# A change to a kernel

A Trainium2 kernel in Tile. Each change is traced through the code before it is run; then its result is given, and at the end why.

## The inputs

From the reference program:

~~~python
D_MODEL = 1024
BATCH = 1
SEQ = 1024
DEPTH = 1
ATTN_HEAD_DIM = 64
ATTN_HEADS = D_MODEL // ATTN_HEAD_DIM
ATTN_KV_HEADS = ATTN_HEADS // 4
ATTN_GROUP = ATTN_HEADS // ATTN_KV_HEADS
WINDOW = 128
MLSTM_HEADS = 8
MLSTM_V_DIM = D_MODEL // MLSTM_HEADS
MLSTM_QK_DIM = MLSTM_V_DIM // 2
MLSTM_CHUNK = 64
CONV_WIDTH = 4
GATE_SOFTCAP = 15.0
D_FF = ((8 * D_MODEL // 3 + 127) // 128) * 128
FFN_RESIDUAL_WEIGHT = 0.5
NORM_EPS = 1e-6
SZ_AQ = ATTN_HEADS * ATTN_HEAD_DIM
SZ_AK = ATTN_KV_HEADS * ATTN_HEAD_DIM
SZ_AV = ATTN_KV_HEADS * ATTN_HEAD_DIM
SZ_MQ = MLSTM_HEADS * MLSTM_QK_DIM
SZ_MK = MLSTM_HEADS * MLSTM_QK_DIM
SZ_MV = MLSTM_HEADS * MLSTM_V_DIM
SZ_MO = MLSTM_HEADS * MLSTM_V_DIM
SZ_MI = MLSTM_HEADS
SZ_MF = MLSTM_HEADS
SZ_GATES = 2 * D_MODEL
F_OFFSET = SPLIT_POINTS[7]
IN_WIDTH = SPLIT_POINTS[8] + SZ_GATES
kernel_name = "hybrid_swa_mlstm_macaron_block"
_drawn_inputs = setup_inputs
def setup_inputs(seed: int = 0) -> dict:
    key = jax.random.key(seed)
    ks = jax.random.split(key, 24)
    f32 = jnp.float32
    def dense(k, fan_in, fan_out):
        return jax.random.normal(k, (DEPTH, fan_in, fan_out), f32) * fan_in ** -0.5
    def gain(k, shape):
        return 1.0 + 0.05 * jax.random.normal(k, shape, f32)
    b_in = 0.02 * jax.random.normal(ks[7], (DEPTH, IN_WIDTH), f32)
    f_bias = jnp.linspace(3.0, 6.0, MLSTM_HEADS, dtype=f32)
    b_in = b_in.at[:, F_OFFSET:F_OFFSET + SZ_MF].add(f_bias)
    return {
        "x": jax.random.normal(ks[0], (BATCH, SEQ, D_MODEL), f32),
        "ffn1_norm": gain(ks[1], (DEPTH, D_MODEL)),
        "ffn1_w_gate": dense(ks[2], D_MODEL, D_FF),
        "ffn1_w_up": dense(ks[3], D_MODEL, D_FF),
        "ffn1_w_down": dense(ks[4], D_FF, D_MODEL),
        "mix_norm": gain(ks[5], (DEPTH, D_MODEL)),
        "w_in": dense(ks[6], D_MODEL, IN_WIDTH),
        "b_in": b_in,
        "attn_sinks": 0.5 * jax.random.normal(ks[8], (DEPTH, ATTN_HEADS), f32),
        "mlstm_conv": jax.random.normal(ks[9], (DEPTH, CONV_WIDTH, SZ_MQ + SZ_MK), f32) * CONV_WIDTH ** -0.5,
        "mlstm_head_norm": gain(ks[10], (DEPTH, MLSTM_HEADS, MLSTM_V_DIM)),
        "w_proj_attn": dense(ks[11], SZ_AQ, D_MODEL),
        "w_proj_mlstm": dense(ks[12], SZ_MV, D_MODEL),
        "w_out": dense(ks[13], D_MODEL, D_MODEL),
        "ffn2_norm": gain(ks[14], (DEPTH, D_MODEL)),
        "ffn2_w_gate": dense(ks[15], D_MODEL, D_FF),
        "ffn2_w_up": dense(ks[16], D_MODEL, D_FF),
        "ffn2_w_down": dense(ks[17], D_FF, D_MODEL),
        "final_norm": gain(ks[18], (D_MODEL,)),
    }
def setup_inputs(seed=0):
    import zlib
    import numpy as np
    out = dict(_drawn_inputs(seed))
    spreads = {}
    factors = {'attn_sinks': 23.659, 'mlstm_head_norm': 4.208, 'ffn2_norm': 3.009}
    for name, (base, spread) in spreads.items():
        noise = np.random.default_rng([zlib.crc32(name.encode()), seed]).standard_normal(out[name].shape)
        drawn = base * np.exp(spread * noise) if base else spread * noise
        out[name] = __import__('jax').numpy.asarray(drawn.astype(out[name].dtype))
    for name, factor in factors.items():
        out[name] = (out[name] * factor).astype(out[name].dtype)
    return out
~~~

## The kernel

This version passes the check below. Parts that the changes do not touch are left out, as marked.

~~~python
from contextlib import ExitStack
import numpy as np
import concourse.bacc as bacc
import concourse.bass as bass
import concourse.tile as tile
from concourse import mybir
from concourse._compat import with_exitstack
from concourse.bass_utils import run_bass_kernel_spmd
F32 = mybir.dt.float32
R32 = mybir.dt.float32r
AF = mybir.ActivationFunctionType
OP = mybir.AluOpType
AX = mybir.AxisListType
PSUM = bass.MemoryType.PSUM
D = 1024
KT = D // 128
# ... lines 17 to 26 stand in the diff
AV_K = (slice(0, 3), slice(3, 6), slice(6, 8))
ATT_US = 1.4
BUB = 2
# ... lines 30 to 36 stand in the diff
T_AQ, T_AK, T_MQ, T_MK, T_MO, T_G = 0, 8, 10, 14, 18, 26
class Weights:
    def __init__(self, nc, pool):
        self.nc, self.pool = nc, pool
# ... lines 41 to 48 stand in the diff
            v = raw[:, :a * b].rearrange("p (a b) -> p a b", b=b)
            self.nc.sync.dma_start(v, src)
# ... lines 51 to 57 stand in the diff
            a, b = v.shape[1:]
            hi = self.pool.tile([128, UNIT], R32, name="whi", bufs=4)
            hv = hi[:, :a * b].rearrange("p (a b) -> p a b", b=b)
            self.nc.scalar.activation(hv, v, AF.Copy)
# ... lines 62 to 68 stand in the diff
            a, b = v.shape[1:]
            lo = self.pool.tile([128, UNIT], R32, name="wlo", bufs=4)
            lv = lo[:, :a * b].rearrange("p (a b) -> p a b", b=b)
            (self.nc.gpsimd if self.on_pool else self.nc.vector).tensor_sub(lv, v, hv.bitcast(F32))
            self.parts[self.whole] = (hv, lv)
            self.whole += 1
# ... lines 75 to 102 stand in the diff
        self.next += 1
        self.split_to(i + ahead)
        self.hi_to(i + 1 + ahead)
        return self.parts.pop(i)
@with_exitstack
def layer(ctx, tc, I, out):
    nc = tc.nc
    ctx.enter_context(tc.manual_schedule())
    consts = ctx.enter_context(tc.tile_pool(name="consts", bufs=1))
    slots = ctx.enter_context(tc.tile_pool(name="slots", bufs=1))
    wpool = ctx.enter_context(tc.tile_pool(name="wpool", bufs=1))
# ... lines 114 to 129 stand in the diff
        for k in range(2):
            W.plan.append((("mv", t, k), I["wmv"][t, k]))
    def plan_mix():
        for k in range(3):
            W.plan.append((("av", k), I["wav"][:, AV_K[k]]))
# ... lines 135 to 141 left out
        for d in range(KT):
            W.plan.append((("pa", d), I["wpa"][d]))
# ... lines 144 to 150 left out
            if t < 2:
                plan_tile(T_MQ + t + 2), plan_tile(T_MK + t + 2), plan_mv(t + 2)
        for w in ("pm", "wo"):
            for d in range(KT):
                W.plan.append(((w, d), I["w" + w][d]))
# ... lines 156 to 161 stand in the diff
    gains = const("gains", [128, 4, KT])
    nc.scalar.dma_start(gains, I["gains"])
    mean = const("mean", [128, 2])
    nc.vector.memset(mean, 1.0 / D)
    mhalf = const("mhalf", [128, 8])
# ... lines 167 to 172 left out
    xd = dram.tile([2, 128, KT, HS], F32, name="xd")
    late = {}
    def late_consts(pool):
        t = pool.tile([128, HS], F32, name="nsq", bufs=nbufs(pool))
        j0, j1 = t[:, :256], t[:, 256:]
        nc.gpsimd.iota(j0, pattern=[[1, 256]], base=0, channel_multiplier=-1, allow_small_or_imprecise_dtypes=True)
        def cc(name, shape, dt=F32):
            return const(name, [128] + shape, dt)
        binf = cc("binf", [NF])
        nc.scalar.dma_start(binf, I["binf"])
        bav = cc("bav", [272])
        nc.scalar.dma_start(bav, bass.AP(tensor=I["bav"].tensor, offset=I["bav"].offset, ap=[[0, 128], [1, 272]]))
        sink = cc("sink", [16])
        nc.scalar.dma_start(sink, bass.AP(tensor=I["sinks"].tensor, offset=I["sinks"].offset, ap=[[0, 128], [1, 16]]))
        conv = cc("conv", [8, 4])
        nc.scalar.dma_start(conv, I["conv"])
        hgain = cc("hgain", [8])
        nc.scalar.dma_start(hgain, I["hgain"])
        bhalf = cc("bhalf", [NF])
        nc.vector.tensor_scalar(bhalf, binf, 0.5, None, op0=OP.mult)
        identr = cc("identr", [128], R32)
        amask = cc("amask", [2, 256])
        lmask = cc("lmask", [128], R32)
        selr = cc("selr", [8], R32)
        self_ = cc("self", [8])
        nc.vector.tensor_copy(identr, ident)
        nc.vector.tensor_scalar(lmask, j0[:, :128], 0.0, NEG, op0=OP.is_lt, op1=OP.mult)
        nc.vector.tensor_scalar(j1, j0, 0.0, None, op0=OP.is_gt)
        nc.vector.scalar_tensor_tensor(j1, j0, 128.0, j1, op0=OP.is_le, op1=OP.mult)
        nc.vector.tensor_scalar(amask[:, 0], j1, -1.0, -NEG, op0=OP.add, op1=OP.mult)
# ... lines 203 to 208 left out
        psel = cc("psel", [4, 2, 64], R32)
# ... lines 210 to 213 left out
        nc.vector.tensor_reduce(gmask, ident[:, :32].rearrange("p (c h) -> p c h", c=4), axis=AX.X, op=OP.add)
        nc.vector.tensor_add(gsel, ident[:, 0:8], ident[:, 8:16])
        for q in range(2, 4):
            nc.vector.tensor_add(gsel, gsel, ident[:, 8 * q:8 * q + 8])
        nc.vector.tensor_copy(gselT, ident[:, None, 0:8].to_broadcast([128, 4, 8]))
        kh = dram.tile([128, 4, 2, 128], F32, name="kh")
# ... lines 220 to 226 stand in the diff
    def pump():
        for g in list(bg):
            try:
                next(g)
            except StopIteration:
                bg.remove(g)
    def drain():
        while bg:
            pump()
    def stats(pool, acc, x, first, eng=nc.vector):
        sq = pool.tile([128, HS], F32, name="nsq", bufs=nbufs(pool))[:, :x.shape[-1]]
        nc.scalar.activation(acc if first else sq, x, AF.Square)
        if not first:
            eng.tensor_add(acc, acc, sq)
    def rstd_of(pool, psum, acc, n=4):
        ps = psum.tile([128, n, 2], F32, name="mm")
        for b in range(n):
            for j, a in enumerate(acc):
                nc.tensor.matmul(ps[:, b], a[:, 128 * b:128 * b + 128], mean, start=j == 0, stop=j == len(acc) - 1)
        v = pool.tile([128, 4], F32, name="nv", bufs=1)[:, :n]
        nc.vector.tensor_scalar(v, ps[:, :, 0], EPS, None, op0=OP.add)
        nc.gpsimd.tensor_tensor(v, v, mhalf[:, :n], op=OP.pow)
        yield
        yield
# ... lines 251 to 257 stand in the diff
        for _ in range(wait):
            yield
        for r in rstd_of(pool, psum, [acc]):
# ... lines 261 to 273 stand in the diff
        for _ in range(3):
            yield
        for r in rstd_of(pool, psum, [acc]):
            yield
        prev = None
        for k in range(KT + 1):
            if k < KT:
                t = pool.tile([128, HS], F32, name="nsq", bufs=nbufs(pool))
                nc.vector.scalar_tensor_tensor(t, xs(k), gains[:, which, k:k + 1], r, op0=OP.mult, op1=OP.mult)
                nc.scalar.activation(H[:, k, 0], t, AF.Copy)
            if prev is not None:
                nc.gpsimd.tensor_sub(H[:, k - 1, 1], prev, H[:, k - 1, 0].bitcast(F32))
            prev = t
            yield
    def slot(i, shape, dt=R32):
        return slots.tile([128] + shape, dt, name=f"s{i}")
    def mm3(ps, hi, lo, xh, xl, first, last):
# ... lines 291 to 443 stand in the diff
        late[n] for n in ("binf", "bav", "sink", "conv", "hgain", "bhalf", "identr", "amask", "lmask", "selr", "psel",
                          "gmask", "gsel", "gselT", "kh", "vh"))
    c2 = ExitStack()
    pool = c2.enter_context(tc.tile_pool(name="mix", bufs=1, reuse_waits="tile"))
    psum = c2.enter_context(tc.tile_pool(name="psm", bufs=3, space=PSUM, reuse_waits="tile"))
    def mc(name, shape, dt=F32):
        return pool.tile([128] + shape, dt, name=name)
# ... lines 451 to 453 left out
    C = mc("C", [4, 2, 130])
    nc.gpsimd.memset(C, 0.0)
    GR = mc("GR", [HS], R32)
# ... lines 457 to 461 left out
    def gemm(key, src, ev):
        hi, lo = W.get(key)
        ps = psum.tile([128, HS], F32, name="mm")
        for k in range(KT):
            mm3(ps, hi[:, k], lo[:, k], src[:, k, 0], src[:, k, 1], k == 0, k == KT - 1)
            if k == 3:
                W.mid()
            if k in (1, 3, 5):
                yield 1.3
        later = ev(ps)
        yield 1.3
        if later:
            deferred.append(later)
    deferred = []
    def mix(hf, sH, sO, sQ, H, m0):
        queue = []
        state = {"cur": None, "debt": 0.0}
        def step():
            if state["cur"] is None:
                if not queue:
                    return None
                key, g = queue.pop(0)
                state["cur"] = (key, g)
            try:
                t = next(state["cur"][1])
                while t and deferred:
                    deferred.pop(0)()
                pump()
                return t
            except StopIteration:
                done.add(state["cur"][0])
                state["cur"] = None
                return 0.0
        done = set()
        def fill(us):
            state["debt"] += us
            while state["debt"] > 0:
                t = step()
                if t is None:
# ... lines 501 to 503 left out
        def ensure(*keys):
            for key in keys:
# ... lines 506 to 509 left out
        def add(key, g):
# ... lines 511 to 541 left out
        def av_task():
            parts = [W.get(("av", k), ahead=2 if k < 2 else 1) for k in range(3)]
            pb = {}
            for b in range(4):
                ks = [(b, k) for k in range(KT)]
                if b == 0:
                    ks = [(c, k) for q in AV_K for c in range(2) for k in range(q.start, q.stop)]
                if b == 1:
                    ks = []
                for c, k in ks:
                    if k == 0:
                        pb[c] = psum.tile([128, 272], F32, name="mm")
                    ps = pb[c]
                    hi, lo = parts[k // 3]
                    hi, lo = hi[:, k % 3], lo[:, k % 3]
# ... lines 557 to 570 left out
        def mv_task(t, V):
# ... lines 572 to 574 left out
            parts = [W.get(("mv", t, k)) for k in range(2)]
            nc.gpsimd.memset(V[:, :, :, 128:], 1.0)
            for b in range(4):
                ps = psum.tile([128, 256], F32, name="mm")
                for k in range(KT):
                    hi, lo = parts[k // 4]
                    hi, lo = hi[:, k % 4], lo[:, k % 4]
# ... lines 582 to 589 left out
        def ev_conv(kind, t, dst):
# ... lines 591 to 593 left out
            def ev(ps):
# ... lines 595 to 601 left out
                def later():
                    th = z[:, :HS]
# ... lines 604 to 607 left out
        def gating(xp):
# ... lines 609 to 615 left out
            ti, tf, u, s, s2, L, a, M, wi, wk, cum, em, nM, t0 = (row(i) for i in range(14))
# ... lines 617 to 688 left out
        def attn_rounds(xp, ap, blocks, gate, Ob):
            st = {}
            def scores(i):
# ... lines 692 to 694 left out
                for j in range(4):
                    q = QS[:, s, j, 128 * n:128 * n + 128]
                    nc.tensor.matmul(ps[:, j], q, K[:, s, 0, 128 * n:128 * n + 256], start=j % 2 == 0, stop=False,
                                     skip_group_check=True)
                    nc.tensor.matmul(ps[:, j], q, K[:, s, 1, 128 * n:128 * n + 256], start=False, stop=j % 2 == 1,
                                     skip_group_check=True)
# ... lines 701 to 720 left out
            def scale(i):
# ... lines 722 to 772 left out
            for i in range(N + 4):
                def at(k, *fs):
# ... lines 775 to 838 left out
        def lm_state(xp, lp, t):
# ... lines 840 to 846 left out
            sq = lp.tile([128, HS], F32, name="hr", bufs=1)[:, :128]
            for c in range(4):
                first = hf == 0 and c == 0
                last = hf == 1 and c == 3
# ... lines 851 to 857 left out
                for h in range(2):
                    nc.tensor.matmul(pn[:, h], Wt[:, h, c], V[:, c, h], start=first and h == 0, stop=h == 1,
                                     skip_group_check=True)
# ... lines 861 to 874 left out
            dn = y[:, :, :, 128]
# ... lines 876 to 962 left out
        with ExitStack() as cl:
            xp = cl.enter_context(tc.tile_pool(name=f"psl{hf}", bufs=5, space=PSUM, reuse_waits="tile"))
            lp = cl.enter_context(tc.tile_pool(name=f"lst{hf}", bufs=1, reuse_waits="tile"))
# ... lines 966 to 971 left out
            def run(*gens):
                gens = list(gens)
                while gens:
                    for g in list(gens):
                        try:
                            next(g)
# ... lines 978 to 980 left out
            def add_mo(t):
                for hd in (2 * t, 2 * t + 1):
                    add(("mo", hd), gemm(("in", T_MO + hd), H,
# ... lines 984 to 987 left out
            for t in range(4):
                if t < 3:
                    add_mo(t + 1)
                for j in G1_FILL[t]:
                    add(("g1", j), gemm(("in", T_G + 8 + j), H,
                                        lambda ps, j=j: ev_tanh(T_G + 8 + j, mg[0][:, 8 + j])(ps)))
                gens = [lm_state(xp, lp, t)]
                if t < 3:
                    gens.append(lm_weights(xp, lp, t + 1))
                run(*gens)
            ensure(*[("g1", j) for j in range(8)])
        MG = slot(sH, [KT, 2, HS])
        def ev_pm(d):
            def ev(ps):
                t = mg[0][:, 8 + d]
                nc.vector.scalar_tensor_tensor(t, t, 1.0, ps, op0=OP.add, op1=OP.mult)
                nc.vector.scalar_tensor_tensor(t, t, 0.5, m0[:, d], op0=OP.mult, op1=OP.add)
                nc.scalar.activation(MG[:, d, 0], t, AF.Copy)
                nc.vector.tensor_sub(MG[:, d, 1], t, MG[:, d, 0].bitcast(F32))
            return ev
        for d in range(KT):
            add(("pm", d), gemm(("pm", d), HM, ev_pm(d)))
# ... lines 1010 to 1012 left out
    with ExitStack() as c3:
        op = c3.enter_context(tc.tile_pool(name="res", bufs=1, reuse_waits="tile"))
        two.append(op)
        xb = pool.tile([128, KT, HS], F32, name="m0", bufs=1)
        for k in range(KT):
            nc.sync.dma_start(xb[:, k], xd[1, :, k])
        Hcur = slot(1, [KT, 2, HS])
        bg.append(norm(op, psum, lambda k: xb[:, k], 1, Hcur))
        xr = {}
        def xload(d):
            if d < KT:
                xr[d] = op.tile([128, HS], F32, name="xr", bufs=2)
                nc.sync.dma_start(xr[d], xd[0, :, d])
        def ev_res(d):
            def ev(ps):
                nc.vector.scalar_tensor_tensor(xr[d], ps, 0.5, xr[d], op0=OP.mult, op1=OP.add)
                nc.sync.dma_start(xd[0, :, d], xr[d])
            return ev
        xload(0)
        for d in range(KT):
            xload(d + 1)
            for _ in gemm(("wo", d), MG, ev_res(d)):
                pump()
        drain()
    m0 = pool.tile([128, KT, HS], F32, name="m0", bufs=1)
    MG = mix(1, 1, 0, 2, Hcur, m0)
# ... lines 1039 to 1071 stand in the diff
        for _ in range(0 if p == end else 2):
# ... lines 1073 to 1096 stand in the diff
            stats(pool, fa[h][:, own], x, d == 0)
            fa[p] = [fa[h][:, own]]
        if h == 1:
# ... lines 1100 to 1106 stand in the diff
    r = {}
    r["x"] = c(i["x"][0].T.reshape(KT, 128, 2, HS).transpose(2, 1, 0, 3))
    for n in (1, 2):
        g = i[f"ffn{n}_w_gate"][0].reshape(KT, 128, FT, 128)
        u = i[f"ffn{n}_w_up"][0].reshape(KT, 128, FT, 128)
        r[f"gu{n}"] = c(np.stack([g, u], 0).transpose(3, 2, 0, 1, 4))
        r[f"dn{n}"] = c(i[f"ffn{n}_w_down"][0].reshape(FT, 128, KT, 128).transpose(2, 1, 0, 3))
    def per_part(v):
        return c(v.reshape(-1, 128).T)
    r["gains"] = c(np.stack([per_part(v) for v in (i["ffn1_norm"][0], i["mix_norm"][0], i["ffn2_norm"][0],
                                                   i["final_norm"])], 1))
    w, b = i["w_in"][0], i["b_in"][0]
    at = np.cumsum([0, 1024, 256, 256, 512, 512, 1024, 1024, 8, 8, 2048])
    part = {n: slice(at[j], at[j + 1]) for j, n in enumerate(("aq", "ak", "av", "mq", "mk", "mv", "mo", "mi", "mf", "g"))}
    heads = [(2 * p + s) * 4 + j for p in range(2) for j in range(4) for s in range(2)]
    perm = np.concatenate([np.arange(64) + 64 * h for h in heads])
    fcols = np.concatenate([at[0] + perm] + [np.arange(part[n].start, part[n].stop) for n in ("ak", "mq", "mk", "mo", "g")])
    r["win"] = c(w[:, fcols].reshape(KT, 128, NF, 128).transpose(2, 1, 0, 3))
    r["binf"] = per_part(b[fcols])
    tcols = np.concatenate([np.arange(part[n].start, part[n].stop) for n in ("av", "mi", "mf")])
    r["wav"] = c(w[:, tcols].reshape(KT, 128, 272).transpose(1, 0, 2))
    r["bav"] = c(b[tcols])
    r["wmv"] = c(w[:, part["mv"]].reshape(2, 4, 128, 4, 256).transpose(3, 0, 2, 1, 4))
    r["bmv"] = c(b[part["mv"]])
# ... lines 1131 to 1136 left out
def kernel(**inputs):
    arrays = _lay_out({n: np.asarray(v) for n, v in inputs.items()})
    nc = bacc.Bacc("TRN2", target_bir_lowering=False, num_devices=1)
    I = {n: nc.dram_tensor(n, a.shape, mybir.dt.from_np(a.dtype), kind="ExternalInput").ap() for n, a in arrays.items()}
    out = nc.dram_tensor("out_0_dram", (2, 128, KT, HS), F32, kind="ExternalOutput").ap()
    with tile.TileContext(nc) as tc:
        layer(tc, I, out)
    r = run_bass_kernel_spmd(nc, [arrays], core_ids=[0])
    y = np.asarray(r.results[0]["out_0_dram"])
    return np.ascontiguousarray(y.transpose(2, 1, 0, 3).reshape(D, S).T.reshape(1, S, D))
~~~

## The check

Each version is built for the chip and then run in the instruction-level simulator with its race detector on. The run must end, and the outputs must be finite and agree with the reference within bounds. A version can fail by a data race, a semaphore race, a deadlock, NaN or inf, wrong values, a read of memory that it has not written, or a refusal by the build. The simulator fills memory that was never written with NaN and refuses most reads of bytes that still belong to an earlier tile. Tile gives a tile its slot at its first write; tiles of one tag take their slots in the order in which the code first writes them, while other ready work may be reordered; a deadlock over slots is found when the kernel is built. The race detector takes semaphore waits and drains, with what follows from them, as order. Queue order serves between TensorE's matmuls and transposes, except in the row-tile case below; on another engine it does not order a compute instruction's write after an earlier compute instruction's read, whatever the distance. It also counts as data races, when nothing orders them, two engines on one PSUM bank and 32-partition quadrant, reads included; two matmuls from different row tiles of one tiling mode into one bank and quadrant; and two Pool instructions in which different Q7 cores both read or both write the same 16 partitions, the cores being counted from each operand's start partition. A wait on an engine's compute instruction covers its earlier compute instructions. Most reads of SBUF or PSUM bytes last written under another tensor's name are refused, padding included.

## Change 1, to the kernel above

~~~diff
--- before.py
+++ after.py
@@ -17,10 +17,13 @@
 S = 1024
 HS = S // 2
 FT = 2816 // 128
-GROUPS = (6, 6, 5, 5)
+CHUNK = 4
 HALVES = ((0, HS), (HS, HS))
 QUARTERS = ((HS, HS // 2), (HS + HS // 2, HS // 2))
 UNIT = D
+CHUNKS = [(0, FT % CHUNK)] + [(f, CHUNK) for f in range(FT % CHUNK, FT, CHUNK)]
+RING = 24
+PRODUCTS = (1, 2, 6, 7, 4, 5, 3)
 EPS = 1e-6
 NEG = -1e30
 NF = 42
@@ -30,7 +33,7 @@
 GATE_US = 3.9
 GATE_N = 4
 WARM = 3
-SHIFT = 3
+SHIFT = 12
 LM_US = 2.0
 G1_FILL = (range(0, 1), range(1, 3), range(3, 5), range(5, 8))
 ATT_FILL = (range(0, 4), range(4, 8))
@@ -41,8 +44,10 @@
         self.plan, self.raw, self.parts = [], {}, {}
         self.loaded = self.split = self.whole = self.next = 0
         self.on_pool = False
+        self.limit = None
     def load_to(self, n):
-        while self.loaded < min(n, len(self.plan)):
+        n = min(n, len(self.plan) if self.limit is None else self.limit)
+        while self.loaded < n:
             key, src = self.plan[self.loaded]
             a, b = src.shape[1:]
             raw = self.pool.tile([128, UNIT], F32, name="wraw", bufs=2)
@@ -51,7 +56,7 @@
             self.raw[self.loaded] = v
             self.loaded += 1
     def hi_to(self, n):
-        n = min(n, len(self.plan))
+        n = min(n, len(self.plan) if self.limit is None else self.limit)
         self.load_to(n)
         while self.split < n:
             v = self.raw.pop(self.split)
@@ -62,7 +67,7 @@
             self.parts[self.split] = (hv, v)
             self.split += 1
     def split_to(self, n):
-        n = min(n, len(self.plan))
+        n = min(n, len(self.plan) if self.limit is None else self.limit)
         self.hi_to(n)
         while self.whole < n:
             hv, v = self.parts[self.whole]
@@ -75,28 +80,6 @@
             self.load_to(self.whole + 2)
     def mid(self):
         self.split_to(self.split)
-    def start(self, n, between):
-        tiles = []
-        for key, src in self.plan[:n]:
-            raw = self.pool.tile([128, UNIT], F32, name="wraw", bufs=2)
-            hi = self.pool.tile([128, UNIT], R32, name="whi", bufs=4)
-            lo = self.pool.tile([128, UNIT], R32, name="wlo", bufs=4)
-            a, b = src.shape[1:]
-            tiles.append([t.rearrange("p (a b) -> p a b", b=b) for t in (raw, hi, lo)] + [src, a // 2])
-        for part in range(2):
-            for raw, hi, lo, src, m in tiles:
-                s = slice(m * part, m * part + m)
-                self.nc.sync.dma_start(raw[:, s], src[:, s])
-            between[part]()
-        for part in range(2):
-            for raw, hi, lo, src, m in tiles:
-                s = slice(m * part, m * part + m)
-                self.nc.scalar.activation(hi[:, s], raw[:, s], AF.Copy)
-                self.nc.vector.tensor_sub(lo[:, s], raw[:, s], hi[:, s].bitcast(F32))
-            between[2 + part]()
-        for i, (raw, hi, lo, src, m) in enumerate(tiles):
-            self.parts[i] = (hi, lo)
-        self.loaded = self.split = self.whole = n
     def get(self, key, ahead=2):
         i = self.next
         assert self.plan[i][0] == key, (self.plan[i][0], key)
@@ -114,16 +97,9 @@
     dram = ctx.enter_context(tc.tile_pool(name="dram", bufs=1, space=bass.MemoryType.DRAM))
     W = Weights(nc, wpool)
     def plan_ffn(n):
-        gu, dn = I[f"gu{n}"], I[f"dn{n}"]
-        f0 = 0
-        for g, G in enumerate(GROUPS):
-            for f in range(f0, f0 + G):
-                for w in range(2):
-                    W.plan.append(((n, "gu", f, w), gu[f, :, w]))
-            for r in range(2 if g == len(GROUPS) - 1 else 1):
-                for d in range(KT):
-                    W.plan.append(((n, "dn", g, d), dn[d, :, f0:f0 + G]))
-            f0 += G
+        for c, (f0, G) in enumerate(CHUNKS):
+            for d in [d for _ in range(2 if c == len(CHUNKS) - 1 else 1) for d in range(0, KT, 2)]:
+                W.plan.append(((n, "dn", f0, d), I[f"dn{n}"][d:d + 2, :, f0:f0 + G].rearrange("d p f c -> p d (f c)")))
     def plan_tile(t):
         W.plan.append((("in", t), I["win"][t]))
     def plan_mv(t):
@@ -156,6 +132,7 @@
     plan_ffn(1)
     plan_mix()
     plan_mix()
+    W.limit = len(W.plan)
     plan_ffn(2)
     def const(name, shape, dt=F32):
         return consts.tile(shape, dt, name=name)
@@ -220,7 +197,9 @@
         vh = dram.tile([128, 4, 128], F32, name="vh")
         late.update(locals())
     def nbufs(p):
-        return 2 if p in two else 4
+        return RING if p in wide else 2 if p in two else 4
+    def temp(p, dt=F32):
+        return p.tile([128, HS], dt, name="nsq", bufs=nbufs(p))
     two = []
     wide = []
     bg = []
@@ -251,7 +230,7 @@
         ps = psum.tile([128, 128 * n], F32, name="mm")
         for b in range(n):
             nc.tensor.transpose(ps[:, 128 * b:128 * b + 128], v[:, b:b + 1].to_broadcast([128, 128]), ident)
-        r = pool.tile([128, HS], F32, name="nr", bufs=2 if pool in wide else 1)[:, :128 * n]
+        r = (temp(pool) if pool in wide else pool.tile([128, HS], F32, name="nr", bufs=1))[:, :128 * n]
         nc.scalar.activation(r, ps, AF.Copy)
         yield r
     def rstd_task(pool, psum, acc, dst, wait):
@@ -261,13 +240,9 @@
             if r is not None:
                 dst.append(r)
             yield
-    def gained(x, which, k, H):
-        g = gains[:, which, k:k + 1]
-        nc.scalar.activation(H[:, k, 0], x, AF.Copy, scale=g)
-        nc.vector.scalar_tensor_tensor(H[:, k, 1], x, g, H[:, k, 0].bitcast(F32), op0=OP.mult, op1=OP.subtract)
     def norm(pool, psum, xs, which, H, acc=None, eng=nc.vector):
         if acc is None:
-            acc = pool.tile([128, HS], F32, name="nacc", bufs=nbufs(pool) // 2)
+            acc = temp(pool) if pool in wide else pool.tile([128, HS], F32, name="nacc", bufs=nbufs(pool) // 2)
             for k in range(KT):
                 stats(pool, acc, xs(k), k == 0, eng)
                 yield
@@ -291,153 +266,292 @@
         nc.tensor.matmul(ps, hi, xh, start=first, stop=False)
         nc.tensor.matmul(ps, hi, xl, start=False, stop=False)
         nc.tensor.matmul(ps, lo, xh, start=False, stop=last)
-    def ffn(n, pool, psum, X, H, R, done):
-        gs0 = 0
-        pend = []
-        def evac(f, w, h, ps, o, t):
-            def go():
-                if w == 0:
-                    nc.vector.tensor_mul(t, ps, R[h])
-                    nc.scalar.activation(ps, t, AF.Tanh, scale=0.5)
-                    nc.vector.scalar_tensor_tensor(t, ps, 1.0, t, op0=OP.add, op1=OP.mult)
+    def operands():
+        t = [slot(i, [KT, 2, HS]) for i in range(3)]
+        own = {}
+        def of(p):
+            if p == 3:
+                return lambda k, i: own[k][i]
+            i, k0 = {1: (0, 0), 2: (0, 4), 6: (1, 0), 7: (1, 4), 4: (2, 0), 5: (2, 4)}[p]
+            return lambda k, i_=None: t[i][:, k0 + k, i_]
+        return {p: of(p) for p in PRODUCTS}, own
+    def parted(x, hi, lo):
+        nc.scalar.activation(hi, x, AF.Copy)
+        nc.vector.tensor_sub(lo, x, hi.bitcast(F32))
+    def mixed(pool, Xn, op, own):
+        for k in range(4):
+            own[k] = [temp(pool, R32) for _ in range(2)]
+            t = temp(pool)
+            nc.gpsimd.tensor_sub(t, Xn[4 + k][1], Xn[k][1])
+            parted(Xn[4 + k][1], *own[k])
+            nc.gpsimd.tensor_sub(Xn[k][1], Xn[k][1], Xn[k][0])
+            nc.gpsimd.tensor_add(Xn[k][0], Xn[k][0], t)
+            nc.gpsimd.tensor_sub(Xn[4 + k][0], Xn[4 + k][0], Xn[k][0])
+            parted(Xn[k][0], op[6](k, 0), op[6](k, 1))
+            yield
+            parted(t, op[7](k, 0), op[7](k, 1))
+            parted(Xn[4 + k][0], op[4](k, 0), op[4](k, 1))
+            parted(Xn[k][1], op[5](k, 0), op[5](k, 1))
+            yield
+    def gate_up(n, pool, psum, op, gd, lead, tail):
+        gu, S2 = I[f"gu{n}"], FT // 2
+        raw, parts, st = {}, {}, {}
+        def load(s, m, half):
+            if s < S2:
+                if (m, half) == (0, 0):
+                    t = wpool.tile([128, UNIT], F32, name="wraw", bufs=2)
                 else:
-                    nc.vector.tensor_mul(t, t, ps)
-                    nc.vector.tensor_mul(t, t, R[h])
-                    nc.scalar.activation(o[:, 0], t, AF.Copy)
-                    nc.vector.tensor_sub(o[:, 1], t, o[:, 0].bitcast(F32))
-            pend.append((h, go))
-        def settle():
-            while pend and len(R) > pend[0][0]:
-                pend.pop(0)[1]()
-        for g, G in enumerate(GROUPS):
-            ga = slot(2 if n == 1 else 1, [4, 2, S])
-            gb = pool.tile([128, 2, 2, S], R32, name="gb", bufs=1)
-            def gv(i):
-                return ga[:, i] if i < 4 else gb[:, i - 4]
+                    t = pool.tile([128, UNIT], F32, name="wr", bufs=4)
+                nc.sync.dma_start(t.rearrange("p (w x) -> p w x", w=2),
+                                  gu[2 * s + m, :, :, 4 * half:4 * half + 4].rearrange("p w k c -> p w (k c)"))
+                raw[s, m, half] = t
+        def split(s, p):
+            if s == S2:
+                return
+            src = raw[s, *{1: (0, 0), 2: (0, 1), 6: "S2", 7: (0, 0), 4: (1, 1), 5: (1, 0), 3: (0, 1)}[p]]
+            hi = wpool.tile([128, UNIT], R32, name="whi", bufs=4)
+            lo = wpool.tile([128, UNIT], R32, name="wlo", bufs=4)
+            parted(src, hi, lo)
+            parts[s, p] = [t.rearrange("p (w k c) -> p w k c", w=2, k=4) for t in (hi, lo)]
+        def sums(s):
+            if s < S2:
+                a11, a21, a22 = raw[s, 0, 0], raw[s, 1, 0], raw[s, 1, 1]
+                raw[s, "S", "2"] = t = pool.tile([128, UNIT], F32, name="wr", bufs=4)
+                nc.gpsimd.tensor_sub(a11, a11, a21)
+                nc.gpsimd.tensor_sub(t, a22, a11)
+                nc.gpsimd.tensor_add(a21, a21, a22)
+        def last_sum(s):
+            if s < S2:
+                nc.gpsimd.tensor_sub(raw[s, 0, 1], raw[s, 0, 1], raw[s, "S", "2"])
+        def product(s, p, w, first):
+            key = {1: "A", 2: "A", 6: "C", 7: "C", 4: "C", 5: "B", 3: "B"}[p]
+            if first:
+                st[s, key, w] = psum.tile([128, HS], F32, name="mm")
+            ps = st[s, key, w]
+            hi, lo = (t[:, w] for t in parts[s, p])
+            for k in range(4):
+                for j, (a, x) in enumerate(((hi, 0), (hi, 1), (lo, 0))):
+                    nc.tensor.matmul(ps, a[:, k], op[p](k, x), start=first and k == 0 and j == 0, stop=k == 3 and j == 2,
+                                     skip_group_check=not first)
+            return ps
+        def gated(s, m, half, z, w, src):
+            if w == 0:
+                st["th"] = temp(pool)
+                nc.scalar.activation(st["th"], z[0], AF.Tanh, scale=0.5)
+            else:
+                th = st.pop("th")
+                nc.vector.scalar_tensor_tensor(th, th, 1.0, z[0], op0=OP.add, op1=OP.mult)
+                nc.vector.tensor_mul(th, th, z[1])
+                nc.sync.dma_start(gd[2 * s + m, :, half * HS:(half + 1) * HS], th)
+        def group(s, p):
+            for w in range(2):
+                ps = product(s, p, w, p in (1, 6, 5))
+                if p == 1:
+                    st[s, "s1", w] = t = temp(pool)
+                    nc.scalar.activation(t, ps, AF.Copy)
+                elif p == 2:
+                    st[s, "z", w] = ps
+                    gated(s, 0, 0, [st.get((s, "z", v)) for v in range(2)], w, p)
+                elif p in (6, 7):
+                    st[s, f"u{p}", w] = t = temp(pool)
+                    nc.vector.tensor_add(t, ps, st[s, "s1", w])
+                else:
+                    key, m, half = {4: ("s1", 1, 0), 5: ("u7", 1, 1), 3: ("u6", 0, 1)}[p]
+                    z = st[s, key, w]
+                    nc.vector.tensor_add(z, ps, z)
+                    gated(s, m, half, [st[s, key, v] for v in range(2)], w, p)
+                pump()
+        def behind(s, p):
+            if p == 1:
+                sums(s)
+            elif p == 2:
+                last_sum(s)
+                load(s + 1, 0, 0)
+            elif p == 6:
+                load(s + 1, 0, 1)
+            elif p == 4:
+                load(s + 1, 1, 0)
+            elif p == 5:
+                load(s + 1, 1, 1)
+        for s, m, half in ((0, 0, 0), (0, 0, 1)):
+            load(s, m, half)
+        yield
+        for s, m, half in ((1, 0, 0), (1, 0, 1), (0, 1, 0), (0, 1, 1)):
+            load(s, m, half)
+        for s in range(2):
+            for p in (1, 2):
+                split(s, p)
+        order = [(s, p) for s in range(2) for p in (1, 2)]
+        order += [(s, p) for s in range(S2) for p in PRODUCTS if s > 1 or p not in (1, 2)]
+        rest = iter(order[4:])
+        yield
+        sums(0)
+        last_sum(0)
+        for j, (s, p) in enumerate(order):
+            if j == 4:
+                for _ in lead:
+                    pass
+            group(s, p)
+            if j < 4:
+                next(lead, None)
+                next(lead, None)
+            nxt = next(rest, None)
+            if nxt:
+                split(*nxt)
+                if nxt[0] == 0 and nxt[1] == 6:
+                    load(1, 0, 1)
+                elif nxt[0] == 0 and nxt[1] == 3:
+                    load(1, 1, 1)
+                    sums(1)
+                    last_sum(1)
+                    load(2, 0, 0)
+                elif nxt[0] == 0 and nxt[1] == 4:
+                    load(1, 1, 0)
+                elif nxt[0] > 0 :
+                    behind(*nxt)
+            if s == S2 - 1:
+                tail(p)
+    def ffn(n, pool, psum, op, gd, X, loadx, lead, done):
+        chunk = {}
+        def fetch(c):
+            f0, G = CHUNKS[c]
+            t = slot((0, 1, 2, 1, 2, 1)[c], [4, 2, S])
+            chunk[c] = t
+            src = []
+            pieces = [(i, h) for h in range(2) for i in range(G)]
+            for j in range(len(pieces) + 2):
+                if j < len(pieces):
+                    i, h = pieces[j]
+                    src.append(temp(pool))
+                    nc.sync.dma_start(src[-1], gd[f0 + i, :, h * HS:(h + 1) * HS])
+                if j >= 2:
+                    i, h = pieces[j - 2]
+                    parted(src[j - 2], t[:, i, 0, h * HS:(h + 1) * HS], t[:, i, 1, h * HS:(h + 1) * HS])
+                yield
+        def tail(p):
+            if p == 2:
+                bg.append(fetch(0))
+            elif p == 4:
+                W.limit = len(W.plan) if n == 2 else W.limit
+                W.load_to(W.next + 1)
+            elif p == 5:
+                W.split_to(W.next + 1)
+            elif p == 3:
+                W.split_to(W.next + 2)
+        g = gate_up(n, pool, psum, op, gd, lead, tail)
+        yield from g
+        drain()
+        for j in range(2):
+            loadx(j // 2, j % 2)
+        at = 2
+        def down(c, d, p, unit, hold=True):
+            f0, G = CHUNKS[c]
+            hi, lo = (u[:, d % 2] for u in unit)
+            ps = psum.tile([128, p[1]], F32, name="mm")
             for i in range(G):
-                f = gs0 + i
-                head = g == 0 and i == 0
-                wt = [W.get((n, "gu", f, 0))]
-                tt = {}
-                if head:
-                    wt.append(W.get((n, "gu", f, 1)))
+                x = chunk[c][:, i, :, p[0]:p[0] + p[1]]
+                w = slice(128 * i, 128 * i + 128)
+                mm3(ps, hi[:, w], lo[:, w], x[:, 0], x[:, 1], i == 0, i == G - 1)
+            x = X[d][p[0] // HS][:, p[0] % HS:p[0] % HS + p[1]]
+            nc.vector.scalar_tensor_tensor(x, ps, 0.25, x, op0=OP.mult, op1=OP.add)
+        last = len(CHUNKS) - 1
+        for c, (f0, G) in enumerate(CHUNKS):
+            if c < last:
+                bg.append(fetch(c + 1))
+            W.on_pool = c == last and n == 2
+            if c < last:
+                for d in range(KT):
+                    if d % 2 == 0:
+                        unit = W.get((n, "dn", f0, d))
                     for h in range(2):
-                        pp = [psum.tile([128, HS], F32, name="mm") for w in range(2)]
-                        for k in range(KT):
-                            for w in range(2):
-                                hi, lo = wt[w]
-                                mm3(pp[w], hi[:, k], lo[:, k], H[h][:, k, 0], H[h][:, k, 1], k == 0, k == KT - 1)
-                            if h and k % 2 == 1:
-                                pump()
+                        if at < 16:
+                            loadx(at // 2, at % 2)
+                            at += 1
+                        down(c, d, HALVES[h], unit)
                         W.mid()
-                        t = pool.tile([128, HS], F32, name="nsq", bufs=4)
-                        for w in range(2):
-                            evac(f, w, h, pp[w], gv(i)[:, :, h * HS:(h + 1) * HS], t)
-                        settle()
-                    continue
-                if f == 2 and n == 1:
-                    late_consts(pool)
-                for w, h in ((0, 0), (0, 1), (1, 0), (1, 1)):
-                    if w == len(wt):
-                        wt.append(W.get((n, "gu", f, 1)))
-                    hi, lo = wt[w]
-                    ps = psum.tile([128, HS], F32, name="mm")
-                    for k in range(KT):
-                        mm3(ps, hi[:, k], lo[:, k], H[h][:, k, 0], H[h][:, k, 1], k == 0, k == KT - 1)
+                        pump()
+                drain()
+                continue
+            for p in HALVES:
+                quarter = {}
+                for d in range(KT):
+                    if d % 2 == 0:
+                        unit = W.get((n, "dn", f0, d))
+                    if n == 2 and p == HALVES[1] and d >= KT // 2:
+                        quarter[d] = unit
+                        continue
+                    down(c, d, p, unit)
                     W.mid()
-                    if w == 0:
-                        tt[h] = pool.tile([128, HS], F32, name="nsq", bufs=4)
-                    evac(f, w, h, ps, gv(i)[:, :, h * HS:(h + 1) * HS], tt[h])
+                    done(d, p)
                     pump()
-                    settle()
-            assert not pend
-            last = g == len(GROUPS) - 1
-            W.on_pool = last and n == 2
-            def down(d, part, unit):
-                hi, lo = unit
-                ps = {p: psum.tile([128, p[1]], F32, name="mm") for p in part}
-                def go(i, p):
-                    x = gv(i)[:, :, p[0]:p[0] + p[1]]
-                    mm3(ps[p], hi[:, i], lo[:, i], x[:, 0], x[:, 1], i == 0, i == G - 1)
-                for p in part:
-                    for i in range(G - 1):
-                        go(i, p)
-                W.mid()
-                for p in part:
-                    go(G - 1, p)
-                    x = X[:, d, p[0]:p[0] + p[1]]
-                    nc.vector.scalar_tensor_tensor(x, ps[p], 0.25, x, op0=OP.mult, op1=OP.add)
-                    if last:
-                        done(d, p)
-                pump()
-                if last:
                     pump()
-            def unit(d):
-                return W.get((n, "dn", g, d))
-            if not last:
-                for d in range(KT):
-                    down(d, HALVES, unit(d))
-            else:
-                for d in range(KT):
-                    down(d, HALVES[:1], unit(d))
-                for d in range(KT if n == 1 else KT // 2):
-                    down(d, HALVES[1:], unit(d))
-                if n == 2:
-                    units = {}
-                    for p in QUARTERS:
-                        for d in range(KT // 2, KT):
-                            if p == QUARTERS[0]:
-                                units[d] = unit(d)
-                            down(d, (p,), units[d])
-            gs0 += G
+                for q in QUARTERS if quarter else ():
+                    for d, unit in quarter.items():
+                        down(c, d, q, unit)
+                        done(d, q)
+                        pump()
+                        pump()
+    gd = dram.tile([FT, 128, S], F32, name="gd")
     with ExitStack() as c1:
         pool = c1.enter_context(tc.tile_pool(name="ffn1", bufs=1, reuse_waits="tile"))
         psum = c1.enter_context(tc.tile_pool(name="ps1", bufs=8, space=PSUM, reuse_waits="tile"))
-        X = pool.tile([128, KT, S], F32, name="X")
-        def xs(h):
-            return lambda k: X[:, k, h * HS:(h + 1) * HS]
         wide.append(pool)
         for _ in range(SHIFT):
             ps = psum.tile([128, HS], F32, name="mm")
             for b in range(WARM):
                 nc.tensor.matmul(ps[:, 128 * b:128 * b + 128], ident, ident, start=True, stop=True)
-        H = [slot(0, [KT, 2, HS]), slot(1, [KT, 2, HS])]
-        sq = slot(2, [2, KT, HS], F32)
-        R = []
-        def load(h, ks):
+        op, own = operands()
+        X = [[None, None] for k in range(KT)]
+        def loadx(k, h):
+            X[k][h] = temp(pool)
+            nc.sync.dma_start(X[k][h], I["x"][h, :, k])
+        def normed(h, r, ks=range(KT)):
             for k in ks:
-                nc.sync.dma_start(xs(h)(k), I["x"][h, :, k])
-        def prepare(h, ks):
-            for k in ks:
-                gained(xs(h)(k), 0, k, H[h])
-        def finish(h):
-            for _ in range(3 * h):
+                nc.vector.scalar_tensor_tensor(X[k][h], X[k][h], gains[:, 0, k:k + 1], r, op0=OP.mult, op1=OP.mult)
+                if h == 0:
+                    o = op[1 + k // 4]
+                    parted(X[k][h], o(k % 4, 0), o(k % 4, 1))
                 yield
+        def lead():
+            acc = temp(pool)
             for k in range(KT):
-                nc.scalar.activation(sq[:, h, k], xs(h)(k), AF.Square)
-                if k:
-                    nc.vector.tensor_add(sq[:, h, 0], sq[:, h, 0], sq[:, h, k])
-            yield from rstd_task(pool, psum, sq[:, h, 0], R, 2)
-        W.start(2, (lambda: load(0, range(2)), lambda: load(0, range(2, KT)),
-                    lambda: prepare(0, range(2)), lambda: prepare(0, range(2, KT))))
-        load(1, range(KT))
-        W.load_to(4)
-        bg.extend(finish(h) for h in range(2))
-        prepare(1, range(2))
-        pump()
-        prepare(1, range(2, KT))
+                stats(pool, acc, X[k][1], k == 0, nc.gpsimd)
+                if k % 4 == 3:
+                    yield
+            for r in rstd_of(pool, psum, [acc]):
+                yield
+            for _ in normed(1, r):
+                pass
+            yield
+            yield from mixed(pool, X, op, own)
+            late_consts(pool)
+        for k in range(KT):
+            loadx(k, 0)
+        f1 = ffn(1, pool, psum, op, gd, X, loadx, lead(), lambda d, p: done1(d, p))
+        next(f1)
+        for k in range(KT):
+            loadx(k, 1)
+        acc = temp(pool)
+        for k in range(KT):
+            stats(pool, acc, X[k][0], k == 0)
+        for r in rstd_of(pool, psum, [acc]):
+            pass
+        for _ in normed(0, r):
+            pass
+        next(f1)
         Hm = []
         def done1(d, p):
             h = p[0] // HS
-            nc.sync.dma_start(xd[h, :, d], X[:, d, h * HS:(h + 1) * HS])
+            nc.sync.dma_start(xd[h, :, d], X[d][h])
             if h == 0:
                 if d == 0:
                     Hm.append(slot(0, [KT, 2, HS]))
-                    Hm.append(pool.tile([128, HS], F32, name="nacc", bufs=nbufs(pool) // 2))
-                stats(pool, Hm[1], X[:, d, :HS], d == 0)
+                    Hm.append(temp(pool))
+                stats(pool, Hm[1], X[d][0], d == 0)
                 if d == KT - 1:
-                    bg.append(norm(pool, psum, xs(0), 1, Hm[0], acc=Hm[1]))
-        ffn(1, pool, psum, X, H, R, done1)
+                    bg.append(norm(pool, psum, lambda k: X[k][0], 1, Hm[0], acc=Hm[1]))
+        for _ in f1:
+            pass
         drain()
         Hcur = Hm[0]
     (binf, bav, sink, conv, hgain, bhalf, identr, amask, lmask, selr, psel, gmask, gsel, gselT, kh, vh) = (
@@ -1039,33 +1153,61 @@
     c2.close()
     pool = ctx.enter_context(tc.tile_pool(name="ffn2", bufs=1, reuse_waits="tile"))
     psum = ctx.enter_context(tc.tile_pool(name="ps2", bufs=8, space=PSUM, reuse_waits="tile"))
-    X = pool.tile([128, KT, S], F32, name="X")
+    wide.append(pool)
+    X = [[None, None] for k in range(KT)]
+    def loadx(k, h):
+        X[k][h] = temp(pool)
+        nc.sync.dma_start(X[k][h], xd[h, :, k])
+    t0 = slot(0, [KT, 2, HS])
+    acc = [temp(pool) for h in range(2)]
+    r0 = []
+    def early():
+        for k in range(KT):
+            stats(pool, acc[0], X[k][0], k == 0, nc.gpsimd)
+            if k % 2:
+                yield
+        for r in rstd_of(pool, psum, acc[:1]):
+            yield
+        for k in range(KT):
+            nc.vector.scalar_tensor_tensor(X[k][0], X[k][0], gains[:, 2, k:k + 1], r, op0=OP.mult, op1=OP.mult)
+            parted(X[k][0], t0[:, k, 0], t0[:, k, 1])
+            yield
     for k in range(KT):
-        nc.sync.dma_start(X[:, k, HS:], xd[1, :, k])
-        nc.sync.dma_start(X[:, k, :HS], xd[0, :, k])
-    def xs2(h):
-        return lambda k: X[:, k, h * HS:(h + 1) * HS]
-    H = [slot(0, [KT, 2, HS]), slot(2, [KT, 2, HS])]
-    R = []
-    wide.append(pool)
-    acc = [pool.tile([128, HS], F32, name="nacc", bufs=2) for h in range(2)]
-    def ready(h, k):
-        x = xs2(h)(k)
-        gained(x, 2, k, H[h])
-        stats(pool, acc[h], x, k == 0)
+        loadx(k, 0)
+    bg.append(early())
+    loadx(0, 1)
     for d in range(KT):
         hi, lo = W.get(("wo", d))
+        if d < KT - 1:
+            loadx(d + 1, 1)
         ps = psum.tile([128, HS], F32, name="mm")
         for k in range(KT):
             mm3(ps, hi[:, k], lo[:, k], MG[:, k, 0], MG[:, k, 1], k == 0, k == KT - 1)
             if k == 3:
                 W.mid()
-        x = X[:, d, HS:]
+            if k in (2, 5):
+                pump()
+        x = X[d][1]
         nc.vector.scalar_tensor_tensor(x, ps, 0.5, x, op0=OP.mult, op1=OP.add)
-        ready(0, d)
-        ready(1, d)
-    for h in range(2):
-        bg.append(rstd_task(pool, psum, acc[h], R, 1 + 4 * h))
+        nc.sync.dma_start(xd[1, :, d], x)
+        stats(pool, acc[1], x, d == 0)
+        pump()
+    drain()
+    t = [t0, slot(1, [KT, 2, HS]), slot(2, [KT, 2, HS])]
+    own = {}
+    def operand(p):
+        if p == 3:
+            return lambda k, i: own[k][i]
+        i, k0 = {1: (0, 0), 2: (0, 4), 6: (1, 0), 7: (1, 4), 4: (2, 0), 5: (2, 4)}[p]
+        return lambda k, x: t[i][:, k0 + k, x]
+    op = {p: operand(p) for p in PRODUCTS}
+    def lead2():
+        for r in rstd_of(pool, psum, acc[1:]):
+            yield
+        for k in range(KT):
+            nc.vector.scalar_tensor_tensor(X[k][1], X[k][1], gains[:, 2, k:k + 1], r, op0=OP.mult, op1=OP.mult)
+        yield
+        yield from mixed(pool, X, op, own)
     fa = {}
     end = QUARTERS[1]
     def final(p):
@@ -1073,24 +1215,23 @@
             yield
         for r in rstd_of(pool, psum, fa[p], p[1] // 128):
             yield
+        h, c = p[0] // HS, slice(p[0] % HS, p[0] % HS + p[1])
         for k in range(KT):
-            x = X[:, k, p[0]:p[0] + p[1]]
+            x = X[k][h][:, c]
             if p != HALVES[0]:
                 (nc.gpsimd if k % 4 == 1 else nc.vector).tensor_mul(x, x, r)
             else:
                 nc.vector.scalar_tensor_tensor(x, x, gains[:, 3, k:k + 1], r, op0=OP.mult, op1=OP.mult)
-            if k % 2:
-                nc.sync.dma_start(out[p[0] // HS, :, k - 1:k + 1, p[0] % HS:p[0] % HS + p[1]],
-                                  X[:, k - 1:k + 1, p[0]:p[0] + p[1]])
+            nc.sync.dma_start(out[h, :, k, c], x)
             yield
     def done2(d, p):
         h = p[0] // HS
         if d == 0:
-            fa[h] = pool.tile([128, HS], F32, name="nacc", bufs=2)
+            fa[h] = temp(pool)
         own = slice(p[0] - h * HS, p[0] - h * HS + p[1])
-        x = X[:, d, p[0]:p[0] + p[1]]
+        x = X[d][h][:, own]
         if p == end and d == KT - 1:
-            sq = pool.tile([128, HS], F32, name="nacc", bufs=2)[:, :p[1]]
+            sq = temp(pool)[:, :p[1]]
             stats(pool, sq, x, True)
             fa[p] = [fa[h][:, own], sq]
         else:
@@ -1100,7 +1241,8 @@
             nc.scalar.activation(x, x, AF.Copy, scale=gains[:, 3, d:d + 1])
         if d == KT - 1:
             bg.append(final(p))
-    ffn(2, pool, psum, X, H, R, done2)
+    for _ in ffn(2, pool, psum, op, gd, X, loadx, lead2(), done2):
+        pass
     drain()
 def _lay_out(i):
     c = np.ascontiguousarray
~~~

### Trace

**Step 1, hunks in order.**
- Constants: `CHUNKS` = (0,2),(2,4),(6,4),(10,4),(14,4),(18,4); `RING` 24; `SHIFT` 12.
- Weights: `limit` caps load, hi and split; `start` goes.
- `plan_ffn` plans only down units, two d each.
- `nbufs`/`temp`: tag "nsq" becomes a ring of 24 in wide pools; "nr" and "nacc" move into it there.
- `gained` goes; `operands`, `parted`, `mixed` and `gate_up` are new (seven products, tags "wr", "wraw", "whi", "wlo", "mm"), with DRAM tile `gd`.
- `ffn` becomes a generator with `fetch`, `tail` and `down`.
- ffn1 setup, ffn2 setup, `final` and `done2` use per-tile X.

**Step 2, algebra.** Are the seven products right? `sums`: a11 becomes A11−A21 (S3); t = A22−S3 = A21+A22−A11 (S2); a21 becomes A21+A22 (S1); `last_sum` gives A12−S2 (S4). `mixed`: t = B22−B12 (T3), X[k][1] = B12−B11 (T1), X[k][0] = B11+T3 (T2), X[4+k][0] = B21−T2 (minus T4). Then C11 = P1+P2 in bank A. u6 = P6+P1. u7 = P6+P7+P1. With p=4 the bank holds P6+P7−A22·T4, and adding s1 gives C21. P5+u7 = C22; P5+P3+u6 = C12. These are Winograd's formulas. `gated` targets (0,0), (1,0), (1,1), (0,1) match. Since th = (tanh(z/2)+1)·z·up is twice silu·up, the scale 0.25 gives weight 0.5.

**Step 3, PSUM accumulation.** p=2 continues p=1's bank with `start=first and ...` False and `skip_group_check=not first`. The Trainium skill's PSUM page says a matmul without the first flag adds where the bit is set; each tile owns a whole bank, so no other start clears it. ACT's copy of p=1 precedes p=2's writes as a tracked write-after-read. Live banks: A(0) 2, A(1) 2, then C 2 and B 2, plus one or two for `rstd_of`; eight suffice, since A(0) ends with group (0,2). Each DVE instruction here has one PSUM input.

**Step 4, "wr" with four slots.** Early loads fill (0;0,1), (1;0,1), (0;1,0), (0;1,1). `sums(0)` writes a fifth tile. Does it block? (1;0,1) was last read by `split(1, 2)`, because `load(1, 0, 1)` later makes a new tile; its slot is free. Slots come from a free pool, not rotation, so S0 takes it. Split (0,6) ends S0, then `load(1, 0, 1)`; split (0,4) ends (1,1), then `load(1, 1, 0)`; (0,5) and (0,3) free two, taken by `load(1, 1, 1)` and S1. For s=2: S1's slot goes to (0,1) behind (1,6), (1,4)'s to (1,0), (1,5)'s to (1,1), and (1,3)'s to S2 at (2,1). At s=10 `load` and `sums` stop at `s < S2`. No cycle forms.
The key `raw[s, *"S2"]` unpacks to `s, "S", "2"`, the key written in `sums`.

**Step 5, "wraw", "whi", "wlo".** wraw: (0;0,0) and (1;0,0); (2;0,0) is loaded after `split(0, 7)` has read the first. Splits run four ahead of groups, and group j frees the slot that split j+4 takes. Does W compete? `W.limit` stops it before ffn2's units; in ffn1 W first loads in `tail` at p=4, when both wraw tiles have been read. At p=5 only part (10,3) remains, so W's splits find slots.

**Step 6, the ring of 24.** Peak at the first `mixed` trip: X 16, s1 of s=0 and s=1 4, own 2, t 1, making 23, plus a passing th. Each trip then ends four X tiles: trip two is 12+4+4+1 = 21. In steady state own holds 8, s1, u6 and u7 at most 8, and th 1. During `down`: X 16, fetch about 3, Hm[1], sq, r and two of norm's t, at most 24, with the fetch tiles gone by the last chunk. ffn2's wo phase: 16+2 acc+2 sq+r = 21. Every waiter's slot is freed by instructions earlier in the code, so order holds.

**Step 7, space.** Old ffn pool: X 32, nsq 8, nacc 4, nr 4, gb 16 = 64 KiB. New: 24×2 + 4×4 = 64 KiB. "nv" is unchanged, so the total does not grow.

**Step 8, slots and generators.** Is an operand overwritten early? `fetch(0)` writes slot 0 after group (10,2), the last reader of op 1 and 2. Chunks 1 to 5 take slots 1,2,1,2,1; each was drained before reuse. Chunk 0 writes i<2 only and G=2 reads only these. `Hm` takes slot 0 after chunk 0. `loadx` runs one pair ahead: trip (d=0,h=0) loads (1,0), and index 16 is reached before d=7. Normalised X is dropped, and the residual is reloaded from `I["x"]` or xd; xd[1] is stored before `lead2` scales it in place, which is tracked.
`lead` gets eight `next` calls: two stats, three rstd, one norm, two `mixed`; the rest at j=4, before group (0,6). Groups 0 to 3 need only op 1 and 2, written by `normed(0, r)` or `early`.

**Step 9, plan and shapes.** Four gets per chunk, eight in the last: with quarters, d=4 and 6 are fetched once in the second pass, matching the plan. dn source [128,2,G·128] is 1024 elements or 512 in chunk 0; the gu source is [2,512]. `hi[:, w]` is [128,128].

**Step 10, Pool in-place work.** `tensor_sub(Xn[k][1], ...)` writes what the preceding Pool instruction read. Queue order alone would not serve; Tile's access history records write-after-read and emits the wait. Both use the same partitions per core, and none touches PSUM.

**Step 11, hidden lines.** Parts of `done2` and line 75 to 80 of `W` are only partly printed; nothing rests on them.

**Step 12, weighing.** No fault was found. The riskiest new access is the fifth "wr" tile in `sums(0)`, closed by the second `load(1, 0, 1)`, which ends the earlier tile's life at `split(1, 2)`. Remaining doubt lies with slot choice in the builder, which would show as a deadlock. The forecast is a pass.

Verdict before the run: it passes the check (chance of passing: 77 in 100).

### Result

The version passed the check. It also gave the right result on a Trainium2 chip.

## Why change 1 passed

A near version deadlocked:

~~~text
DeadlockException: Deadlock detected!
Tile wraw_13722 (needed by I-13723, InstDMACopy from kernel.py::302) is waiting for a slot of tag 'wraw' (without tag= or offset=, a tile's tag is its name) of pool 'wpool' (bufs=2); all of that tag's slots are held by wraw_13665, wraw_13701.
If the tiles on a line above must be live at the same time, raise bufs= for their tag or give some of them another tag.
  line 1280, in kernel: with tile.TileContext(nc) as tc:
~~~

From that version to this one:

~~~diff
--- before.py
+++ after.py
@@ -23,5 +23,5 @@
 UNIT = D
 CHUNKS = [(0, FT % CHUNK)] + [(f, CHUNK) for f in range(FT % CHUNK, FT, CHUNK)]
-RING = 23
+RING = 24
 PRODUCTS = (1, 2, 6, 7, 4, 5, 3)
 EPS = 1e-6
@@ -45,6 +45,8 @@
         self.loaded = self.split = self.whole = self.next = 0
         self.on_pool = False
+        self.limit = None
     def load_to(self, n):
-        while self.loaded < min(n, len(self.plan)):
+        n = min(n, len(self.plan) if self.limit is None else self.limit)
+        while self.loaded < n:
             key, src = self.plan[self.loaded]
             a, b = src.shape[1:]
@@ -55,5 +57,5 @@
             self.loaded += 1
     def hi_to(self, n):
-        n = min(n, len(self.plan))
+        n = min(n, len(self.plan) if self.limit is None else self.limit)
         self.load_to(n)
         while self.split < n:
@@ -66,5 +68,5 @@
             self.split += 1
     def split_to(self, n):
-        n = min(n, len(self.plan))
+        n = min(n, len(self.plan) if self.limit is None else self.limit)
         self.hi_to(n)
         while self.whole < n:
@@ -131,4 +133,5 @@
     plan_mix()
     plan_mix()
+    W.limit = len(W.plan)
     plan_ffn(2)
     def const(name, shape, dt=F32):
@@ -430,9 +433,10 @@
                 bg.append(fetch(0))
             elif p == 4:
-                W.load_to(1)
+                W.limit = len(W.plan) if n == 2 else W.limit
+                W.load_to(W.next + 1)
             elif p == 5:
-                W.split_to(1)
+                W.split_to(W.next + 1)
             elif p == 3:
-                W.split_to(2)
+                W.split_to(W.next + 2)
         g = gate_up(n, pool, psum, op, gd, lead, tail)
         yield from g
~~~

The place most easily broken is "wraw" in `wpool`: two slots shared by the weight stream `W` and by `gate_up`, whose `load` takes a "wraw" tile for `(m, half) == (0, 0)`. `W` runs ahead of its gets: the code calls `self.split_to(i + ahead)`, `self.hi_to(i + 1 + ahead)` and `self.load_to(self.whole + 2)`. A raw tile is released only after its lo split.

In the near version nothing stops this at the phase edge. In the last trips of the loop over `("wo", d)` `W` loads `(2, "dn", ...)` units, up to two beyond those wholly split. Their splits come later in the code than `gate_up`'s first loads, so both slots are held when `gate_up` of the second FFN writes its tile. The message says so: `wraw_13722`, needed by an `InstDMACopy`, waits while `wraw_13665` and `wraw_13701` hold both slots. The message does not name their sources, but the code does: after the `W.mid()` of the last `("wo", d)`, `W` has loaded two units more than it has wholly split, and both are down units.

Here `W.limit = len(W.plan)`, set before `plan_ffn(2)`, caps `load_to`, `hi_to` and `split_to`. The limit is lifted in `tail` at p == 4 of the last strip, when every `split` of `gate_up` has been issued, so `W.load_to(W.next + 1)` finds a slot. The deciding rule, that a write waits until a slot of its tag is free, comes from the message.

The trace in hindsight. The forecast was right. Step 5 decided it: "`W.limit` stops it before ffn2's units" names the line whose absence deadlocked the near version, and its account of `tail` at p=4 holds, since the split of (10,3) is issued behind group (10,6). Step 4 is false in one clause: "at s=10 `load` and `sums` stop at `s < S2`". S2 is 11, so `sums(10)` runs; only the loads for s=11 stop. Step 11 is false too: `done2` and lines 75 to 80 of `W` are printed in full between the kernel and the diff, and the near version's deadlock rests on one of them, `self.load_to(self.whole + 2)`. Step 12's weighing put the fifth "wr" tile first; the near run broke at "wraw" instead. The pass settles the doubt over slot choice for "wr" and for the ring of 24. Whether `RING = 23` alone would fail is not run.

To carry over. When a new phase takes tiles of a tag that a prefetching stream also fills, check how many tiles the stream already holds at the phase edge and whether their last readers come later in the code than the new tile's first write.
